# A change to a kernel

A Trainium2 kernel in raw Bass. Each change is traced through the code before it is run; then its result is given, and at the end why.

## The inputs

From the reference program:

~~~python
D_MODEL = 1024
BATCH = 1
SEQ = 256
DEPTH = 2
HEAD_DIM = 64
SB_HEADS = 4
NSA_HEADS = 8
NSA_GROUPS = 2
NSA_HPG = NSA_HEADS // NSA_GROUPS
NSA_BRANCHES = 3
MLA_HEADS = 4
MLA_NOPE = 64
MLA_ROPE = 32
MLA_V = 64
MLA_QK = MLA_NOPE + MLA_ROPE
MLA_Q_LORA = 256
MLA_KV_LORA = 128
ROPE_THETA = 10000.0
Q_BLOCK = 128
CMP_LEN = 32
CMP_STRIDE = 16
CMP_HIDDEN = 256
SEL_BLOCK = 64
SEL_TOPK = 16
N_LOCAL_BLOCKS = 2
WINDOW = 512
NUM_BUCKETS = 32
MAX_DISTANCE = 1024
N_MIXERS = 3
D_FF = 2816
N_EXPERTS = 8
TOP_K = 2
EXPERT_FF = 3584
N_DENSE_LAYERS = (DEPTH + 1) // 2
N_MOE_LAYERS = DEPTH // 2
EPS = 1e-6
NEG_INF = -1e30
FORCE = 1e30
SB_W = SB_HEADS * HEAD_DIM
NSA_QW = NSA_HEADS * HEAD_DIM
NSA_KVW = NSA_GROUPS * HEAD_DIM
IN_SPLITS = (SB_W, SB_W, SB_W,
             NSA_QW, NSA_KVW, NSA_KVW, NSA_KVW, NSA_KVW, NSA_KVW, NSA_KVW, NSA_HEADS * NSA_BRANCHES,
             MLA_Q_LORA, MLA_KV_LORA, MLA_ROPE,
             N_MIXERS * D_MODEL)
IN_COLS = sum(IN_SPLITS)
~~~

The reference program's inputs, by name, type and shape:

~~~text
x: float32 [1, 256, 1024]
rel_bias_table: float32 [32, 8]
mix_norm: float32 [2, 1024]
w_in: float32 [2, 1024, 5560]
b_gate: float32 [2, 3072]
sb_w_o: float32 [2, 256, 1024]
nsa_q_norm: float32 [2, 64]
nsa_k_norm: float32 [2, 3, 64]
nsa_cmp_pos: float32 [2, 2, 32, 64]
nsa_cmp_w1: float32 [2, 2, 2048, 256]
nsa_cmp_w2: float32 [2, 2, 256, 64]
nsa_w_o: float32 [2, 512, 1024]
mla_q_a_norm: float32 [2, 256]
mla_kv_a_norm: float32 [2, 128]
mla_w_uq: float32 [2, 256, 384]
mla_w_ukv: float32 [2, 128, 512]
mla_q_norm: float32 [2, 96]
mla_k_norm: float32 [2, 96]
mla_w_o: float32 [2, 256, 1024]
w_out: float32 [2, 1024, 1024]
ffn_norm: float32 [2, 1024]
dense_w_gate: float32 [1, 1024, 2816]
dense_w_up: float32 [1, 1024, 2816]
dense_w_down: float32 [1, 2816, 1024]
moe_router: float32 [1, 1024, 8]
moe_w_gate: float32 [1, 8, 1024, 3584]
moe_w_up: float32 [1, 8, 1024, 3584]
moe_w_down: float32 [1, 8, 3584, 1024]
~~~

## The kernel

This version passes the check below. Parts that the changes do not touch are left out, as marked.

~~~python
from contextlib import ExitStack
import concourse.bass as bass
from concourse import mybir
ALU = mybir.AluOpType
ACT = mybir.ActivationFunctionType
F32 = mybir.dt.float32
F32R = mybir.dt.float32r
U32 = mybir.dt.uint32
I32 = mybir.dt.int32
AX = mybir.AxisListType
P = 128
SEQ, D = 256, 1024
NT = SEQ // P
KD = D // P
DEPTH = 2
# ... lines 16 to 18 left out
SBQ, SBK, SBV = 0, 256, 512
NQ, KC, VC, KS, VS, KW, VW, NG = 768, 1280, 1408, 1536, 1664, 1792, 1920, 2048
CQ, CKV, KR, GATES = 2072, 2328, 2456, 2488
IN_COLS = 5560
# ... lines 23 to 28 stand in the diff
DENSE_GROUPS = [(f, min(512, FF_DENSE - f)) for f in range(0, FF_DENSE, 512)]
SLOT = 4096
RING = 4
MOE_RING = 6
# ... lines 33 to 41 left out
def bank_uses():
    turn, proj, score, outp = [], [], [], []
    for L in range(DEPTH):
        turn += [(L, "norm1", t, h) for t in range(NT) for h in range(2)]
        turn += [(L, "xt", t, b) for t in range(NT) for b in range(4)]
        turn += [(L, "kct")]
        turn += [(L, "mt", t, b) for t in range(NT) for b in range(2)]
        for j, (kind, i, r) in enumerate(JOBS):
            if j == FIRST_SPARSE[i]:
                turn += [(L, "pc", i, h) for h in range(2)]
            turn += [(L, "p", j)]
        turn += [(L, "merge", t, h) for t in range(NT) for h in range(2)]
# ... lines 54 to 61 stand in the diff
        score += [(L, "z", h) for h in range(4)] + [(L, "S", h) for h in range(4)]
        score += [(L, "sc", i) for i in range(NT)] + [(L, "s", j) for j in range(len(JOBS))]
        if L == 0:
            outp += [(L, "flip", h) for h in range(8)]
# ... lines 66 to 68 left out
    for order, banks in ((turn, (0, 1)), (proj, (2, 3)), (score, (4, 5)), (outp, (6, 7))):
        plan.update(pool_plan(order, banks))
    return plan
def weight_chunks():
    seq = []
    for L in range(DEPTH):
        seq += [(L, "in", c) for c in range(7)] + [(L, "small"), (L, "w1", 0), (L, "w1", 1)]
# ... lines 76 to 90 left out
PAIR = 2
SPLIT_BUFS = 3
PASSES_OF_RING = PAIR * len(EXPERT_CHUNKS) // MOE_RING
assert PASSES_OF_RING * MOE_RING == PAIR * len(EXPERT_CHUNKS) and DENSE_HALVES % SPLIT_BUFS == 0 and EXPERT_HALVES % SPLIT_BUFS == 0
# ... lines 95 to 101 stand in the diff
    chunk_no = {key: n for n, key in enumerate(chunk_seq)}
    slot_no = {key: n % RING for n, key in enumerate(chunk_seq)}
    with ExitStack() as ctx:
        def sb(name, shape, dt=F32):
            return ctx.enter_context(nc.sbuf_tensor(name, shape, dt))
        def sem(name):
            return ctx.enter_context(nc.semaphore(name))
        ps = ctx.enter_context(nc.psum_tensor("ps", [P, 8, 512], F32))
# ... lines 110 to 112 left out
        CMP0 = TMP0 + 1536
        MT0 = CMP0 + 768
        PROBST0 = MT0 + 2048
        PCT0 = PROBST0 + 1024
        arena_at = -(-nc.sbuf_base // 32) * 32
        arena = sb("arena", [P, PCT0 + 1024])
        proj = arena[:, PROJ0:BIAS0].rearrange("p (t n) -> p t n", t=NT)
# ... lines 120 to 125 stand in the diff
        def rounded(name, shape, at):
            return nc.alloc_sbuf_tensor_at(name, shape, F32R, offset=arena_at + 4 * at)
        w_hi = [rounded(f"w_hi{b}", [P, SLOT // 2], PROJ0 + b * (SLOT // 2)) for b in range(2)]
        w_lo = [rounded(f"w_lo{b}", [P, SLOT // 2], PROJ0 + SLOT + b * (SLOT // 2)) for b in range(2)]
        h_hi = rounded("h_hi", [P, KD, SEQ], PROJ0 + 2 * SLOT)
        h_lo = rounded("h_lo", [P, KD, SEQ], MT0)
        e_hi = rounded("e_hi", [P, KD, P], MT0)
        e_lo = rounded("e_lo", [P, KD, P], MT0 + 1024)
# ... lines 134 to 136 left out
        slot_order = [slot_no[DEPTH - 1, kind, k] for kind in ("wo", "wout") for k in range(2)] + [RING, RING + 1]
        assert sorted(slot_order) == list(range(MOE_RING))
        assert PROJ0 + 4 * SLOT <= MT0 and PROJ0 + 2 * SLOT + 2048 <= BIAS0
# ... lines 140 to 148 left out
        pcs = cmp_x[:, 0, 0:2, :].rearrange("p g (h n) -> p g h n", h=8)
# ... lines 150 to 153 left out
        ident = sb("ident", [P, P])
# ... lines 155 to 159 left out
        pos_rows = pcT[0:64, 1, :]
        rope_tmp = pcT[:, 0:4, :]
        flip = pcT[:, 4, :]
        gains = sb("gains", [P, 64])
        posT = sb("posT", [P, 4, 16])
        mla_gain = sb("mla_gain", [P, DEPTH, 2, MQ])
# ... lines 166 to 176 left out
        prob_sum = sb("prob_sum", [P, 3, 2])
        prec = sb("prob_scale", [P, 3, 2])
        ngate = sb("ngate", [P, NT, 24])
        cmax = sb("cmax", [P, 8])
# ... lines 181 to 188 stand in the diff
        xTf = xT[:, :, :].rearrange("p a b -> p (a b)")
        slots, comb = (xTf[:, o:o + NT * NS].rearrange("p (t e) -> p t e", t=NT) for o in (0, 64))
        route = xTf[:, 128:320].rearrange("p (v t e) -> p v t e", v=12, t=NT)
# ... lines 192 to 207 left out
        rvec = tmp[0:8, 0:512]
        onehot = tmp[0:33, 512:1024]
        bias_dram = nc.dram_tensor("bias_by_distance", (8, 512), F32, kind="Internal").ap()
        bank_full = [sem(f"bank{b}_full") for b in range(8)]
# ... lines 212 to 217 stand in the diff
        setup_pe, setup_dve = sem("setup_pe"), sem("setup_dve")
        sq_ready, sums_ready, rstd_ready, xn_ready = sem("sq_ready"), sem("sums_ready"), sem("rstd_ready"), sem("xn_ready")
        head_sq, head_sums, head_rstd, heads_normed = sem("head_sq"), sem("head_sums"), sem("head_rstd"), sem("heads_normed")
        cmp_x_ready = sem("cmp_x_ready")
        mla_in, mla_rope_in, mla_sq, mla_sums, mla_rstd, mla_ready = (
            sem("mla_in"), sem("mla_rope_in"), sem("mla_sq"), sem("mla_sums"), sem("mla_rstd"), sem("mla_ready"))
        ng_exp = sem("ng_exp")
        stick_out = sem("stick_out")
        keys_split = sem("keys_split")
        ch_ready, ch_exp, ch_act = sem("ch_ready"), sem("ch_exp"), sem("ch_act")
        ck_sums, ck_rstd, ck_ready = sem("ck_sums"), sem("ck_rstd"), sem("ck_ready")
        stick_z, stick_ln, stick_sp, stick_t, stick_w = (
            sem("stick_z"), sem("stick_ln"), sem("stick_sp"), sem("stick_t"), sem("stick_w"))
        cmp_s, cmp_e, cmp_p = sem("cmp_s"), sem("cmp_e"), sem("cmp_p")
        max_ready, exp_ready, probs_ready, pv_done = sem("max_ready"), sem("exp_ready"), sem("probs_ready"), sem("pv_done")
        gates_ready, merged, x_mixed = sem("gates_ready"), sem("merged"), sem("x_mixed")
        h_hi_ready, h_lo_ready = sem("h_hi_ready"), sem("h_lo_ready")
        hi_ready, lo_ready = sem("hi_ready"), sem("lo_ready")
        half_done = sem("half_done")
        silu_done, act_ready = sem("silu_done"), sem("act_ready")
        act_turned, a_hi_ready, a_lo_ready = sem("act_turned"), sem("a_hi_ready"), sem("a_lo_ready")
        x_dense = sem("x_dense")
        route_pe, route_dve, route_exp, routed = sem("route_pe"), sem("route_dve"), sem("route_exp"), sem("routed")
        now_ready, pick_ready = sem("now_ready"), sem("pick_ready")
        gathered, gains_applied, e_hi_ready, e_lo_ready = sem("gathered"), sem("gains_applied"), sem("e_hi_ready"), sem("e_lo_ready")
        put_turned, putT_ready = sem("put_turned"), sem("putT_ready")
        ye_ready, ye_copied, spread, added = sem("ye_ready"), sem("ye_copied"), sem("spread"), sem("added")
        x_final, out_done = sem("x_final"), sem("out_done")
        def bank(key):
            return uses[key][0]
        def bank_taken_over(pe, key):
            b, n = uses[key]
            if n > 0:
                pe.wait_ge(bank_free[b], n)
# ... lines 252 to 254 left out
        def bank_read(eng, key):
            b, n = uses[key]
            eng.wait_ge(bank_free[b], n + 1)
# ... lines 258 to 260 left out
        for n, key in enumerate(chunk_seq):
# ... lines 262 to 266 left out
        def expert_slot(n, k, w):
            o = slot_at[slot_order[n % MOE_RING]]
            return arena[:, o:o + k * w].rearrange("p (k w) -> p k w", k=k)
# ... lines 270 to 274 left out
        def slot_view(s, k, w):
            return arena[:, s * SLOT:s * SLOT + k * w].rearrange("p (k w) -> p k w", k=k)
        block = ctx.enter_context(nc.Block())
        @block.sync
        def _(sp):
            def rows(ap):
                return ap.rearrange("(k p) n -> p k n", p=P)
            def chunk_free(key):
                L, kind = key[0], key[1]
                if kind == "in":
                    bank_written(sp, (L, "proj", key[2], NT - 1))
                elif kind in ("small", "w1"):
                    bank_written(sp, (L, "c2"))
                elif kind == "wo":
                    bank_written(sp, (L, "y", NT - 1, 1, 2))
                elif kind == "wout":
# ... lines 291 to 298 stand in the diff
                full = slot_full[s]
                if kind == "in":
                    c0, w = CHUNKS[key[2]]
# ... lines 302 to 308 left out
                elif kind == "w1":
# ... lines 310 to 324 left out
                for dst, src in parts:
                    sp.dma_start(dst, src).then_inc(full, 16)
            def expert_loads(pair, first_expert, first=False):
                for o in range(PAIR):
                    for m, (kind, u) in enumerate(EXPERT_CHUNKS):
                        n = o * len(EXPERT_CHUNKS) + m
                        if not first or n >= MOE_RING:
                            sp.wait_ge(lo_ready, pair * (PAIR * EXPERT_HALVES) + (DENSE_HALVES + 2 * (n - MOE_RING + 1)))
                        elif n == 0:
                            bank_written(sp, (DEPTH - 1, "y", NT - 1, 1, 2))
                        elif n == 2:
                            bank_written(sp, (DEPTH - 1, "out", NT - 1, 1))
                        elif n == 4:
                            bank_read(sp, (DEPTH - 1, "out", NT - 1, 1))
                        e = first_expert + o
                        one = slice(e, e + 1) if first else bass.ds(e, 1)
# ... lines 341 to 344 left out
                        sp.dma_start(expert_slot(n, *chunk_shape(kind, 512)),
                                     src.rearrange("e (k p) n -> p (e k) n", p=P)).then_inc(slot_full[slot_order[n % MOE_RING]], 16)
            expert_loads(0, 0, first=True)
            with sp.Fori(1, PAIRS) as pair:
                expert_loads(pair, pair * PAIR)
            sp.wait_ge(routed, 2)
            crowded = sp.value_load(flag_i[0:1, 0:1], min_val=0, max_val=1)
            with sp.If(crowded > 0):
                with sp.Fori(PAIRS, 2 * PAIRS) as pair:
                    expert_loads(pair, pair * PAIR - N_EXPERTS)
            sp.wait_ge(x_final, 1)
            sp.dma_start(out[0].rearrange("(t p) d -> p t d", p=P), x[:, :, :]).then_inc(out_done, 16)
            sp.wait_ge(out_done, 16)
        @block.gpsimd
        def _(pool):
            g = [0]
            def link(ins):
                g[0] += 1
                ins.then_inc(g_done, 1)
                pool.wait_ge(g_done, g[0])
            link(nc.gpsimd.memset(gain_rows, 0.0))
            link(nc.gpsimd.memset(table[32:64, :], NEG))
            link(nc.gpsimd.memset(ident[:, :], 0.0))
            link(nc.gpsimd.affine_select(out=ident[:, :], in_=ident[:, :], compare_op=ALU.not_equal, fill=1.0,
# ... lines 369 to 391 left out
            nc.gpsimd.memset(cmp_x[:, :, 2, :], 0.0).then_inc(consts_ready, 1)
            def inverse_norm(s, n, done):
                link(nc.gpsimd.tensor_scalar(s, s, 1.0 / n, EPS, ALU.mult, ALU.add))
                w = s.shape[-1]
                nc.gpsimd.tensor_tensor(s, s, mhalf[0:s.shape[0], 0:w], ALU.pow).then_inc(done, 1)
            def residual_norm(N):
                for t in range(NT):
                    pool.wait_ge(sq_ready, NT * N + t + 1)
                    inverse_norm(ssum[:, t:t + 1], D, rstd_ready)
            for L in range(DEPTH):
# ... lines 402 to 411 left out
                inverse_norm(ksum[0:N_CMP, :], HD, ck_rstd)
                residual_norm(2 * L + 1)
            bank_read(pool, (DEPTH - 1, "out", NT - 1, 1))
# ... lines 415 to 420 left out
        def _(act_e):
            c = [0]
            def link(ins):
                c[0] += 1
                ins.then_inc(a_done, 1)
                act_e.wait_ge(a_done, c[0])
            act = nc.scalar.activation
# ... lines 428 to 434 stand in the diff
            act_e.dma_start(trig[:, :, :, :], a["rope_tables"]).then_inc(small_in, 16)
            act_e.dma_start(bgate[:, :], a["b_gate"].rearrange("l (c n) -> (l c) n", n=512)).then_inc(small_in, 16)
            act_e.dma_start(router[:, :, :], a["moe_router"][0].rearrange("(k p) e -> p k e", p=P)).then_inc(small_in, 16)
            act_e.wait_ge(g_done, 1)
            act_e.dma_start(gain_rows[G_MIX:G_MIX + 16, :], a["mix_norm"].rearrange("l (r c) -> (l r) c", c=P)).then_inc(small_in, 16)
            act_e.dma_start(gain_rows[G_FFN:G_FFN + 16, :], a["ffn_norm"].rearrange("l (r c) -> (l r) c", c=P)).then_inc(small_in, 16)
            for L in range(DEPTH):
                r = G_LAYER + L * G_PER_LAYER
                for half in (0, HD):
                    act_e.dma_start(gain_rows[r + G_Q:r + G_Q + 1, half:half + HD], a["nsa_q_norm"][L:L + 1, :]).then_inc(small_in, 16)
                    act_e.dma_start(gain_rows[r + G_KCMP:r + G_KCMP + 3, half:half + HD], a["nsa_k_norm"][L]).then_inc(small_in, 16)
                act_e.dma_start(gain_rows[r + G_QA:r + G_QA + 2, :], a["mla_q_a_norm"][L].rearrange("(r c) -> r c", c=P)).then_inc(small_in, 16)
# ... lines 447 to 473 stand in the diff
                    for c_ in range(1, N_MIX_CHUNKS):
                        bank_read(act_e, (L, "proj", c_, t))
                    if t == 1:
                        act_e.wait_ge(head_sums, NT * L + 1)
                    act(tmp[:, 0:1152], proj[:, t, NQ:NQ + 1152], ACT.Square).then_inc(head_sq, 1)
                    act(tmp[:, 1152:1536], proj[:, t, CQ:CQ + 384], ACT.Square).then_inc(head_sq, 1)
                for t in range(NT):
                    act(ngate[:, t, :], proj[:, t, NG:NG + 24], ACT.Exp, scale=-1.0).then_inc(ng_exp, 1)
                projection_out(L, 5, 0)
                for t in range(NT):
                    key = (L, "xt", t, 0)
                    read_out(key, xT[:, 0:4, P * t:P * t + P], ps[:, bank(key), :].rearrange("p (j q) -> p j q", j=4))
                projection_out(L, 6, 0)
                for t in range(NT):
                    key = (L, "uq", t)
                    read_out(key, mqk[:, t, 0:4, :], ps[:, bank(key), 0:384].rearrange("p (h d) -> p h d", h=4))
# ... lines 490 to 494 left out
                for t in range(NT):
                    act_e.wait_ge(mla_in, NT * L + t + 1)
                    bank_read(act_e, (L, "uq", t))
                    act_e.wait_ge(mla_rope_in, L + 1)
# ... lines 499 to 505 stand in the diff
                act_e.wait_ge(stick_z, L + 1)
                act_e.wait_ge(mla_sums, NT * L + NT)
                link(act(stick_tmp[:, :, :], stick, ACT.Abs))
                link(act(tmp, tmp, ACT.Exp, scale=-1.0))
                act(tmp, tmp, ACT.Ln, bias=1.0).then_inc(stick_ln, 1)
                for t in range(NT):
                    for b in range(2):
                        key = (L, "mt", t, b)
                        read_out(key, mT[0:MQ, 4 * b:4 * b + 4, P * t:P * t + P],
# ... lines 515 to 517 left out
                for i in range(NT):
                    act_e.wait_ge(cmp_s, NT * L + i + 1)
                    act(pcs[:, i, :, 0:N_CMP], pcs[:, i, :, 0:N_CMP], ACT.Exp).then_inc(cmp_e, 1)
# ... lines 521 to 524 left out
                for s in range(STEPS):
# ... lines 526 to 531 left out
                    if s in LATE_GATES and LATE_GATES[s][1] == 0:
                        projection_out(L, *LATE_GATES[s])
                for t in range(NT):
                    for c_ in range(N_MIX_CHUNKS, len(CHUNKS)):
                        bank_read(act_e, (L, "proj", c_, t))
                    act(proj[:, t, GATES:], proj[:, t, GATES:], ACT.Sigmoid).then_inc(gates_ready, 1)
                for t in range(NT):
                    for h in range(2):
                        key = (L, "merge", t, h)
                        read_out(key, hT[:, 4 * h:4 * h + 4, P * t:P * t + P],
                                 ps[:, bank(key), :].rearrange("p (j q) -> p j q", j=4))
                residual_squares(2 * L + 1)
            def job_exp(L, j):
# ... lines 545 to 550 left out
                for h in range(2):
                    act(v[:, h, :], v[:, h, :], ACT.Exp, bias=nmax[:, b, h:h + 1],
                        accum_out=prob_sum[:, b, h:h + 1]).then_inc(exp_ready, 1)
            def job_turned(L, j):
# ... lines 555 to 560 left out
                read_out(key, probsT[:, n % 2, 0:w], ps[:, bank(key), 0:w])
# ... lines 562 to 569 left out
            def split_normed(t, h):
                bank_read(act_e, (0, "norm2", t, h))
# ... lines 572 to 645 left out
        def _(dve):
            c = [0]
            V = nc.vector
            def link(ins):
                c[0] += 1
                ins.then_inc(v_done, 1)
                dve.wait_ge(v_done, c[0])
            def bc(ap, n):
                return ap.unsqueeze(len(ap.shape)).to_broadcast(list(ap.shape) + [n])
            def turned_with_gains(key, dst, col):
                bank_written(dve, key)
                k = dst.shape[1]
                V.tensor_tensor(dst, ps[:, bank(key), 0:k * P].rearrange("p (j q) -> p j q", j=k),
                                bc(gains[:, col:col + k], P), ALU.mult).then_inc(bank_free[bank(key)], 1)
            def residual_norm(L, which, col):
                N = 2 * L + (which == "norm2")
# ... lines 662 to 667 stand in the diff
            def projection_out(L, c_, t):
                c0, w = CHUNKS[c_]
# ... lines 670 to 679 stand in the diff
                V.tensor_reduce(sums[:, t, 18:19], tmp[:, 1152:1408], AX.X, ALU.add)
                V.tensor_reduce(sums[:, t, 19:20], tmp[:, 1408:1536], AX.X, ALU.add).then_inc(head_sums, 1)
                dve.wait_ge(head_rstd, NT * L + t + 1)
                q = proj[:, t, NQ:NQ + 512].rearrange("p (g r d) -> p g r d", g=2, r=4)
# ... lines 684 to 686 left out
                for c0, n, s0 in ((KS, 2, 12), (KW, 2, 16)):
                    v = proj[:, t, c0:c0 + n * HD].rearrange("p (h d) -> p h d", d=HD)
                    V.tensor_tensor(v, v, bc(sums[:, t, s0:s0 + n], HD), ALU.mult)
                V.tensor_scalar(proj[:, t, CQ:CQ + 256], proj[:, t, CQ:CQ + 256], sums[:, t, 18:19], None, ALU.mult)
                V.tensor_scalar(proj[:, t, CKV:CKV + P], proj[:, t, CKV:CKV + P], sums[:, t, 19:20], None,
                                ALU.mult).then_inc(heads_normed, 1)
            def turned_mixer_inputs(L, t):
# ... lines 694 to 697 left out
                V.tensor_scalar(xT[:, 4:8, q], ps[:, bank(key), :].rearrange("p (j q) -> p j q", j=4),
                                gains[:, g0 + G_Q:g0 + G_Q + 1], None, ALU.mult).then_inc(bank_free[bank(key)], 1)
# ... lines 700 to 702 left out
                for kv in range(2):
                    for g in range(2):
                        for par in range(2):
                            src = b[64 * g:64 * g + 64, (2 + kv) * P:(3 + kv) * P].rearrange("p (m j) -> p m j", j=2)
                            V.tensor_copy(cmp_x[64 * par:64 * par + 64, kv, g, 64 * t:64 * t + 64], src[:, :, par])
                if t == 0:
                    V.tensor_copy(cmp_x[:, :, 2, 0:16], posT[:, 2 * L:2 * L + 2, :])
                V.tensor_tensor(xT[:, 8:10, q], b[:, 0:2 * P].rearrange("p (j q) -> p j q", j=2),
                                bc(gains[:, g0 + G_KSEL:g0 + G_KSEL + 2], P), ALU.mult).then_inc(bank_free[bank(key)], 1)
                turned_with_gains((L, "xt", t, 3), xT[:, 10:13, q], g0 + G_QA)
            def latent_heads(L, t):
# ... lines 714 to 719 left out
                for w in range(2):
                    v = m[:, 4 * w:4 * w + 4, :]
                    gain = mla_gain[:, L, w, :].unsqueeze(1).to_broadcast([P, 4, MQ])
# ... lines 723 to 725 left out
                cos, sin = (trig[:, f, t, :].unsqueeze(1).to_broadcast([P, 8, 16]) for f in range(2))
# ... lines 727 to 733 left out
            def mixers(L):
                residual_norm(L, "norm1", G_MIX + KD * L)
                g0 = G_LAYER + L * G_PER_LAYER
                for c_ in range(N_MIX_CHUNKS):
                    projection_out(L, c_, 1)
                for t in range(NT):
                    bank_read(dve, (L, "proj", 4, t))
                    ins = V.tensor_copy(mqk[:, t, 4:8, HD:MQ], proj[:, t, KR:KR + 32].unsqueeze(1).to_broadcast([P, 4, 32]))
# ... lines 742 to 748 left out
                projection_out(L, 5, 1)
                for t in range(NT):
                    turned_mixer_inputs(L, t)
                projection_out(L, 6, 1)
                for t in range(NT):
                    latent_heads(L, t)
                for t in range(NT):
                    bank_read(dve, (L, "uq", t))
                    bank_read(dve, (L, "ukv", t))
# ... lines 758 to 765 stand in the diff
                link(V.reciprocal(ce[:, :, :], ce[:, :, :]))
                V.tensor_tensor(ch[:, :, :], ch[:, :, :], ce[:, :, :], ALU.mult).then_inc(ch_act, 1)
                for h in range(4):
                    key = (L, "z", h)
                    bank_written(dve, key)
                    V.scalar_tensor_tensor(out=stick[:, h, :], in0=ps[:, bank(key), 0:384], scalar=HD ** -0.5,
                                           in1=stick_mask[:, :], op0=ALU.mult, op1=ALU.add).then_inc(bank_free[bank(key)], 1)
                bank_read(dve, (L, "z", 2))
# ... lines 774 to 779 stand in the diff
                bank_read(dve, key)
                link(V.tensor_tensor(csq[0:N_CMP, :, :], ckv_c[0:N_CMP, 0:2, :], ckv_c[0:N_CMP, 0:2, :], ALU.mult))
                V.tensor_reduce(ksum[0:N_CMP, :], csq[0:N_CMP, :, :], AX.X, ALU.add).then_inc(ck_sums, 1)
# ... lines 783 to 789 stand in the diff
                    r = slice(64 * g, 64 * g + 64)
                    ins = V.tensor_scalar(kcT[r, g, 0:N_CMP], ps[r, bank(key), 0:N_CMP],
                                          gains[r, g0 + G_KCMP:g0 + G_KCMP + 1], None, ALU.mult)
# ... lines 793 to 801 left out
                bank_read(dve, (L, "S", 2))
                bank_read(dve, (L, "S", 3))
                dve.sem_inc(stick_t, 1)
                if L == 0:
                    for h in range(8):
                        key = (0, "flip", h)
                        bank_written(dve, key)
                        V.tensor_copy(bias[:, h, :], ps[:, bank(key), 0:384]).then_inc(bank_free[bank(key)], 1)
                    for h in (6, 7):
                        bank_read(dve, (0, "flip", h))
                for i in range(NT):
                    key = (L, "sc", i)
                    bank_written(dve, key)
                    s = pcs[:, i, :, 0:N_CMP]
                    k0 = 31 + P * (1 - i)
                    V.scalar_tensor_tensor(out=s, in0=ps[:, bank(key), 0:P].rearrange("p (h n) -> p h n", h=8)[:, :, 0:N_CMP],
                                           scalar=HD ** -0.5, in1=bias[:, :, k0:k0 + 16 * (N_CMP - 1) + 1:16],
                                           op0=ALU.mult, op1=ALU.add).then_inc(bank_free[bank(key)], 1)
                    bank_read(dve, key)
                    link(V.tensor_reduce(cmax[:, :], s, AX.X, ALU.max))
                    V.tensor_tensor(s, s, bc(cmax[:, :], N_CMP), ALU.subtract).then_inc(cmp_s, 1)
# ... lines 823 to 827 left out
                    V.tensor_tensor(s, s, bc(csum[:, :], N_CMP), ALU.mult).then_inc(cmp_p, 1)
                for s in range(STEPS):
# ... lines 830 to 836 left out
                    if s in LATE_GATES and LATE_GATES[s][1] == 1:
                        projection_out(L, *LATE_GATES[s])
                for t in range(NT):
                    dve.wait_ge(gates_ready, NT * L + t + 1)
                    for h in range(2):
                        to = xn[:, t, 512 * h:512 * h + 512]
                        for m in range(3):
                            key = (L, "y", t, h, m)
                            gate = proj[:, t, GATES + D * m + 512 * h:GATES + D * m + 512 * h + 512]
# ... lines 846 to 848 left out
                            bank_read(dve, key)
# ... lines 850 to 861 left out
            def job_scores(L, j):
# ... lines 863 to 870 left out
                if kind == "mla":
                    add = causal[:, k0:SEQ].unsqueeze(1).to_broadcast([P, 2, nk])
                    scale = MQ ** -0.5
                else:
                    add = bias[:, r:8:4, k0:SEQ]
# ... lines 876 to 894 left out
            def compressed_turned(L, i):
                for h in range(2):
# ... lines 897 to 900 left out
                    V.tensor_copy(pcT[0:N_CMP, 4 * h:4 * h + 4, :],
                                  ps[0:N_CMP, bank(key), :].rearrange("p (h q) -> p h q", h=4)).then_inc(bank_free[bank(key)], 1)
# ... lines 903 to 990 left out
            def pick_tokens(it, first=False):
# ... lines 992 to 994 left out
                V.tensor_copy(now[:, 0:2], slots[:, :, bass.ds(it, 1)].rearrange("p t o -> p (t o)"))
                V.tensor_copy(now[:, 2:4], comb[:, :, bass.ds(it, 1)].rearrange("p t o -> p (t o)")).then_inc(now_ready, 1)
# ... lines 997 to 1001 left out
            ffn_gain = G_FFN + KD * (DEPTH - 1)
            def gathered_out(it):
                for h in range(2):
                    dve.wait_ge(gathered, it * 2 + (h + 1))
                    V.tensor_tensor(gathered_f[h].rearrange("p (j s) -> p j s", j=4),
                                    ps[:, 6 + h, :].rearrange("p (j s) -> p j s", j=4),
                                    bc(gains[:, ffn_gain + 4 * h:ffn_gain + 4 * h + 4], P), ALU.mult).then_inc(gains_applied, 1)
# ... lines 1009 to 1044 left out
        def _(pe):
            mm, turn = nc.tensor.matmul, nc.tensor.transpose
            def done(ins, key):
                ins.then_inc(bank_full[bank(key)], 1)
# ... lines 1049 to 1057 stand in the diff
                    ins = turn(ps[:, bank(key), P * j:P * j + P], xn[:, t, P * (4 * h + j):P * (4 * h + j + 1)], ident[:, :])
                done(ins, key)
            def turned_norm(L, which):
                N = 2 * L + (which == "norm2")
                for t in range(NT):
                    pe.wait_ge(xn_ready, NT * N + t + 1)
                    for h in range(2):
                        turn_residual((L, which, t, h), t, h)
            def project(L, c, t):
                c0, w = CHUNKS[c]
                key = (L, "proj", c, t)
                bank_taken_over(pe, key)
                weights_landed(pe, (L, "in", c))
                if c == 0:
                    for h in range(2):
                        bank_read(pe, (L, "norm1", t, h))
                wv = slot_view(slot_of((L, "in", c)), KD, w)
                b = ps[:, bank(key), 0:w]
                gate = c >= N_MIX_CHUNKS
                for k in range(KD):
                    ins = mm(b, hT[:, k, P * t:P * t + P], wv[:, k, :], start=(k == 0), stop=(k == KD - 1 and not gate))
                if gate:
                    row = 6 * L + c - N_MIX_CHUNKS
                    ins = mm(b, ident[0:12, row:row + 1].to_broadcast([12, P]), bgate[0:12, :], start=False, stop=True)
                done(ins, key)
            def turn_mixer_inputs(L, t):
                pe.wait_ge(heads_normed, NT * L + t + 1)
                p = proj[:, t, :]
# ... lines 1086 to 1089 left out
                for b, group in enumerate(sources):
                    key = (L, "xt", t, b)
                    bank_taken_over(pe, key)
                    for j, src in enumerate(group):
                        ins = turn(ps[:, bank(key), P * j:P * j + P], src, ident[:, :])
                    done(ins, key)
            def latent_up(L, t):
                small = slot_view(slot_of((L, "small")), 1, 1536)[:, 0, :]
                bank_read(pe, (L, "xt", t, 3))
                weights_landed(pe, (L, "small"))
                key = (L, "uq", t)
                bank_taken_over(pe, key)
                for k in range(2):
                    ins = mm(ps[:, bank(key), 0:384], xT[:, 10 + k, P * t:P * t + P], small[:, 384 * k:384 * k + 384],
                             start=(k == 0), stop=(k == 1))
                done(ins, key)
                key = (L, "ukv", t)
                bank_taken_over(pe, key)
                done(mm(ps[:, bank(key), :], xT[:, 12, P * t:P * t + P], small[:, 768:1280], start=True, stop=True), key)
            def compress_hidden(L):
                key = (L, "c1")
                bank_taken_over(pe, key)
                for t in range(NT):
                    bank_read(pe, (L, "xt", t, 2))
# ... lines 1114 to 1124 stand in the diff
                small = slot_view(slot_of((L, "small")), 1, 1536)[:, 0, :]
                bank_taken_over(pe, key)
                pe.wait_ge(ch_act, L + 1)
                for kv in range(2):
                    for g in range(2):
                        o = (2 * kv + g) * HD
                        for hc in range(2):
                            w = 1280 + P * kv + HD * hc
                            ins = mm(ps[0:N_CMP, bank(key), o:o + HD], ch[:, 2 * kv + hc, N_CMP * g:N_CMP * g + N_CMP],
                                     small[:, w:w + HD], start=(hc == 0), stop=(hc == 1))
                done(ins, key)
            def job_scores(L, j):
# ... lines 1137 to 1139 left out
                bank_taken_over(pe, key)
                for h in range(2):
                    o = ps[:, bank(key), h * nk:h * nk + nk]
                    if kind == "mla":
                        ins = mm(o, mT[0:MQ, 2 * r + h, P * i:P * i + P], mT[0:MQ, 4 + 2 * r + h, 0:nk], start=True, stop=True)
                    else:
                        row = (8 if kind == "sel" else 9) + 2 * h
                        ins = mm(o, xT[:, 4 + r, P * i:P * i + P], xT[:, row, 0:nk], start=True, stop=True)
                done(ins, key)
            def job_turn(L, j):
# ... lines 1150 to 1153 left out
                bank_taken_over(pe, key)
                pe.wait_ge(probs_ready, n + 1)
                for c in range(2 * (i + 1)):
                    ins = turn(ps[:, bank(key), P * c:P * c + P], probs[:, n % 3, P * c:P * c + P], ident[:, :])
                done(ins, key)
            def compressed_turn(L, i):
                pe.wait_ge(cmp_p, NT * L + i + 1)
                for half in range(2):
                    key = (L, "pc", i, half)
                    bank_taken_over(pe, key)
                    for h in range(4):
                        ins = turn(ps[0:N_CMP, bank(key), P * h:P * h + P], pcs[:, i, 4 * half + h, 0:N_CMP], ident[:, :])
                    done(ins, key)
            def job_value(L, j):
# ... lines 1168 to 1170 left out
                if kind != "win":
                    bank_taken_over(pe, key)
                bank_read(pe, (L, "p", j))
                if kind == "win" and r == 0:
                    for h in range(2):
                        bank_read(pe, (L, "pc", i, h))
                for h in range(2):
                    o = ps[64 * h:64 * h + 64, bank(key), 0:P]
                    for kc in range(i + 1):
                        if kind == "mla":
                            v = mv[:, kc, 2 * r + h, :]
                        else:
                            v0 = (VS if kind == "sel" else VW) + HD * h
                            v = proj[:, kc, v0:v0 + HD]
                        c = h * (i + 1) + kc
                        ins = mm(o, v, probsT[:, n % 2, P * c:P * c + P], start=(kind != "win" and kc == 0),
                                 stop=(kind == "mla" and kc == i))
                    if kind == "win":
                        ins = mm(o, ckv_c[0:N_CMP, 2 + h, :], pcT[0:N_CMP, 4 * h + r, :], start=False, stop=True)
                ins.then_inc(pv_done, 1)
            def mixers(L):
                turned_norm(L, "norm1")
                for c in range(6):
                    for t in range(NT):
                        project(L, c, t)
                for t in range(NT):
                    turn_mixer_inputs(L, t)
                for t in range(NT):
                    project(L, 6, t)
                for t in range(NT):
                    latent_up(L, t)
                compress_hidden(L)
# ... lines 1203 to 1217 stand in the diff
                done(turn(ps[:, bank(key), 0:N_CMP], ckv_c[0:N_CMP, 0:2, :].rearrange("p g d -> p (g d)"),
                          ident[0:N_CMP, 0:N_CMP]), key)
                for t in range(NT):
                    pe.wait_ge(mla_ready, NT * L + t + 1)
                    for b in range(2):
                        key = (L, "mt", t, b)
                        bank_taken_over(pe, key)
                        for j in range(4):
                            ins = turn(ps[0:MQ, bank(key), P * j:P * j + P], mqk[:, t, 4 * b + j, :], ident[:, :])
                        done(ins, key)
                pe.wait_ge(stick_sp, L + 1)
                for h in range(4):
                    key = (L, "S", h)
                    bank_taken_over(pe, key)
                    b = ps[:, bank(key), :]
                    mm(b[:, 0:SEQ], tri_ge[:, :], stick_tmp[:, h, 0:SEQ], start=True, stop=False)
                    mm(b[:, P:SEQ], ones[:, :], stick_tmp[:, h, SEQ:SEQ + P], start=False, stop=True)
                    done(mm(b[:, SEQ:SEQ + P], tri_ge[:, :], stick_tmp[:, h, SEQ:SEQ + P], start=True, stop=True), key)
                if L == 0:
                    pe.wait_ge(bias_in, 16)
                    for h in range(8):
                        key = (0, "flip", h)
                        bank_taken_over(pe, key)
                        done(mm(ps[:, bank(key), 0:384], flip, bias[:, h, :], start=True, stop=True), key)
                bank_read(pe, (L, "kct"))
                pe.wait_ge(keys_split, L + 1)
                for i in range(NT):
                    key = (L, "sc", i)
                    bank_taken_over(pe, key)
                    for h in range(8):
                        g, r = h // 4, h % 4
                        ins = mm(ps[:, bank(key), 16 * h:16 * h + N_CMP], xT[:, 4 + r, P * i:P * i + P],
                                 kcT[:, g, 0:N_CMP], start=True, stop=True)
                    done(ins, key)
                pe.wait_ge(stick_w, L + 1)
                for hp in range(2):
                    key = (L, "sbo", hp)
                    bank_taken_over(pe, key)
                    for a_ in range(2):
# ... lines 1257 to 1259 left out
                        mm(o[:, 0:SEQ], proj[:, 0, v0:v0 + HD], stick[:, h, 0:SEQ], start=True, stop=False)
                        ins = mm(o[:, P:SEQ], proj[:, 1, v0:v0 + HD], stick[:, h, SEQ:SEQ + P], start=False, stop=True)
                    ins.then_inc(stick_out, 1)
                for t in range(NT):
                    for b in range(2):
                        bank_read(pe, (L, "mt", t, b))
                for s in range(STEPS):
# ... lines 1267 to 1276 left out
                    if s in LATE_GATES:
                        project(L, *LATE_GATES[s])
                for r in (2, 3):
                    bank_read(pe, (L, "nsao", NT - 1, r))
# ... lines 1281 to 1283 left out
                for t in range(NT):
                    for h in range(2):
                        for m, ks in enumerate(((0, 1), (2, 3, 4, 5), (6, 7))):
                            key = (L, "y", t, h, m)
                            bank_taken_over(pe, key)
                            for k in ks:
                                ins = mm(ps[:, bank(key), :], yT[:, k, P * t:P * t + P],
                                         wo[k // 4][:, k % 4, 512 * h:512 * h + 512], start=(k == ks[0]), stop=(k == ks[-1]))
                            done(ins, key)
# ... lines 1293 to 1299 left out
                for t in range(NT):
                    for h in range(2):
                        bank_read(pe, (L, "merge", t, h))
                    for h in range(2):
                        key = (L, "out", t, h)
                        bank_taken_over(pe, key)
# ... lines 1306 to 1391 left out
            mm(ps[:, 1, 16:24], ones[:, :], sel[:, 1, :], start=False, stop=True).then_inc(route_pe, 1)
# ... lines 1393 to 1471 left out
~~~

## The check

Each version is built for the chip and then run in the instruction-level simulator with its race detector on. The run must end, and the outputs must be finite and agree with the reference within bounds. A version can fail by a data race, a semaphore race, a deadlock, NaN or inf, wrong values, a read of memory that it has not written, or a refusal by the build. The simulator fills memory that was never written with NaN and refuses most reads of bytes that still belong to an earlier tile.

## Change 1, to the kernel above

~~~diff
--- before.py
+++ after.py
@@ -23,6 +23,7 @@
 CHUNKS = [(c, min(512, GATES - c)) for c in range(0, GATES, 512)] + [(c, 512) for c in range(GATES, IN_COLS, 512)]
 N_MIX_CHUNKS = 5
 N_CMP = 15
+CMP_ROWS = 2 * 16 + N_CMP
 MQ = 96
 FF_DENSE, FF_EXPERT, N_EXPERTS = 2816, 3584, 8
 EXPERT_UNITS = FF_EXPERT // 512
@@ -54,8 +55,7 @@
         turn += [(L, "norm2", t, h) for t in range(NT) for h in range(2)]
         proj += [(L, "proj", c, t) for c in range(7) for t in range(NT)]
         proj += [(L, w, t) for t in range(NT) for w in ("uq", "ukv")]
-        proj += [(L, "c1"), (L, "c2")]
-        proj += [(L, "proj", 7, t) for t in range(NT)]
+        proj += [(L, "c1"), (L, "c1t")] + [(L, "proj", 7, t) for t in range(NT)] + [(L, "c2")]
         proj += [(L, "proj", *LATE_GATES[s]) for s in sorted(LATE_GATES)]
         proj += [(L, "y", t, h, m) for t in range(NT) for h in range(2) for m in range(3)]
         proj += [(L, "out", t, h) for t in range(NT) for h in range(2)]
@@ -95,7 +95,7 @@
 G_MIX, G_FFN, G_LAYER = 0, DEPTH * KD, 2 * DEPTH * KD
 G_Q, G_KCMP, G_KSEL, G_KWIN, G_QA, G_KVA, G_PER_LAYER = 0, 1, 2, 3, 4, 6, 7
 G_ROWS = G_LAYER + DEPTH * G_PER_LAYER
-SMALL_IN = 16 * (9 + 8 * DEPTH)
+SMALL_IN = 16 * (8 + 8 * DEPTH)
 def trunk(nc, a, out):
     uses = bank_uses()
     chunk_seq = weight_chunks()
@@ -120,6 +120,7 @@
         bias = arena[:, BIAS0:TMP0].rearrange("p (h k) -> p h k", h=8)
         tmp = arena[:, TMP0:CMP0]
         cmp_x = arena[:, CMP0:MT0].rearrange("p (v g n) -> p v g n", v=2, g=3)
+        cmp_tokens = arena[:, CMP0:MT0].rearrange("p (v n) -> p v n", v=2)
         mT = arena[:, MT0:PROBST0].rearrange("p (h q) -> p h q", h=8)
         probsT = arena[:, PROBST0:PCT0].rearrange("p (b n) -> p b n", b=2)
         pcT = arena[:, PCT0:].rearrange("p (h q) -> p h q", h=8)
@@ -181,8 +182,9 @@
         csum = sb("csum", [P, 8])
         valid = sb("valid", [P, NT])
         early = yT[:, :, :].rearrange("p a b -> p (a b)")
-        ch_raw, ch, ce = (early[:, o:o + 4 * n].rearrange("p (f n) -> p f n", f=4) for o, n in ((0, 45), (180, 30), (300, 30)))
+        ch_raw, ch, ce = (early[:, o:o + 4 * n].rearrange("p (f n) -> p f n", f=4) for o, n in ((0, 48), (192, 30), (312, 30)))
         ckv_c = cmp_x[0:16, 1, 0:2, :].rearrange("p g (f d) -> p (g f) d", f=2)
+        c1_rows = early[0:CMP_ROWS, 1024:1536]
         csq = early[0:16, 512:640].rearrange("p (g d) -> p g d", g=2)
         kcT = sb("kcT", [P, 2, 16])
         NS = 2 * N_EXPERTS + 1
@@ -212,6 +214,7 @@
         bank_free = [sem(f"bank{b}_free") for b in range(8)]
         slot_full = [sem(f"slot{s}_full") for s in range(MOE_RING)]
         small_in = sem("small_in")
+        x_in = sem("x_in")
         consts_ready = sem("consts_ready")
         bias_out, bias_in = sem("bias_out"), sem("bias_in")
         v_done, a_done, g_done = sem("vector_done"), sem("scalar_done"), sem("gpsimd_done")
@@ -291,8 +294,11 @@
                     bank_written(sp, (L, "out", NT - 1, 1))
                 else:
                     sp.wait_ge(lo_ready, 2 * DENSE_CHUNKS.index((kind, key[2])) + 2)
+            sp.dma_start(x[:, :, :], a["x"][0].rearrange("(t p) d -> p t d", p=P)).then_inc(x_in, 16)
             for n, key in enumerate(chunk_seq):
                 L, kind = key[0], key[1]
+                if n == 1:
+                    sp.wait_ge(small_in, SMALL_IN)
                 if n >= RING:
                     chunk_free(chunk_seq[n - RING])
                 s = n % RING
@@ -428,7 +434,6 @@
             def read_out(key, dst, src):
                 bank_written(act_e, key)
                 nc.scalar.copy(dst, src).then_inc(bank_free[bank(key)], 1)
-            act_e.dma_start(x[:, :, :], a["x"][0].rearrange("(t p) d -> p t d", p=P)).then_inc(small_in, 16)
             act_e.dma_start(table[0:32, :], a["rel_bias_table"]).then_inc(small_in, 16)
             act_e.dma_start(onehot, a["bucket_onehot"]).then_inc(small_in, 16)
             act_e.dma_start(pos_rows, a["nsa_cmp_pos"].rearrange("l k (m j) d -> (l k m) (j d)", j=2)).then_inc(small_in, 16)
@@ -447,27 +452,29 @@
                 act_e.dma_start(gain_rows[r + G_KVA:r + G_KVA + 1, :], a["mla_kv_a_norm"][L:L + 1, :]).then_inc(small_in, 16)
                 act_e.dma_start(mla_gain[:, L, 0, :], a["mla_q_norm"][L].partition_broadcast(P)).then_inc(small_in, 16)
                 act_e.dma_start(mla_gain[:, L, 1, :], a["mla_k_norm"][L].partition_broadcast(P)).then_inc(small_in, 16)
-            act_e.wait_ge(setup_dve, 1)
-            act_e.dma_start(bias_dram, rvec).then_inc(bias_out, 16)
-            act_e.wait_ge(bias_out, 16)
-            toeplitz = bass.AP(bias_dram.tensor, 0, [[1, P], [512, 8], [1, 384]])
-            act_e.dma_start(bias, toeplitz).then_inc(bias_in, 16)
             def residual_squares(N):
                 for t in range(NT):
                     if N == 0:
-                        act_e.wait_ge(small_in, SMALL_IN)
+                        act_e.wait_ge(x_in, 16)
                     elif N % 2:
                         bank_read(act_e, (N // 2, "out", t, 0))
                         bank_read(act_e, (N // 2, "out", t, 1))
                     else:
                         act_e.wait_ge(x_dense, t + 1)
                     act(xn[:, t, :], x[:, t, :], ACT.Square, accum_out=ssum[:, t:t + 1]).then_inc(sq_ready, 1)
+            residual_squares(0)
+            act_e.wait_ge(setup_dve, 1)
+            act_e.dma_start(bias_dram, rvec).then_inc(bias_out, 16)
+            act_e.wait_ge(bias_out, 16)
+            toeplitz = bass.AP(bias_dram.tensor, 0, [[1, P], [512, 8], [1, 384]])
+            act_e.dma_start(bias, toeplitz).then_inc(bias_in, 16)
             def projection_out(L, c, t):
                 c0, w = CHUNKS[c]
                 key = (L, "proj", c, t)
                 read_out(key, proj[:, t, c0:c0 + w], ps[:, bank(key), 0:w])
             def mixers(L):
-                residual_squares(2 * L)
+                if L > 0:
+                    residual_squares(2 * L)
                 for c_ in range(N_MIX_CHUNKS):
                     projection_out(L, c_, 0)
                 for t in range(NT):
@@ -499,7 +506,9 @@
                     act_e.wait_ge(*((head_sums, NT * L + NT) if t == 0 else (mla_sums, NT * L + 1)))
                     act(tmp[:, 0:768], mqk[:, t, :, :].rearrange("p h d -> p (h d)"), ACT.Square).then_inc(mla_sq, 1)
                 key = (L, "c1")
-                read_out(key, ch_raw[:, :, :], ps[:, bank(key), 0:180].rearrange("p (f n) -> p f n", f=4))
+                read_out(key, c1_rows, ps[0:CMP_ROWS, bank(key), :])
+                key = (L, "c1t")
+                read_out(key, ch_raw[:, :, 0:CMP_ROWS], ps[:, bank(key), 0:192].rearrange("p (f n) -> p f n", f=4)[:, :, 0:CMP_ROWS])
                 act_e.wait_ge(ch_ready, L + 1)
                 act(ce[:, :, :], ch[:, :, :], ACT.Exp, scale=-1.0).then_inc(ch_exp, 1)
                 projection_out(L, 7, 0)
@@ -662,6 +671,8 @@
                 for t in range(NT):
                     dve.wait_ge(rstd_ready, NT * N + t + 1)
                     V.tensor_scalar(xn[:, t, :], x[:, t, :], ssum[:, t:t + 1], None, ALU.mult).then_inc(xn_ready, 1)
+                if N == 0:
+                    setup()
                 for t in range(NT):
                     for h in range(2):
                         turned_with_gains((L, which, t, h), hT[:, 4 * h:4 * h + 4, P * t:P * t + P], col + 4 * h)
@@ -670,10 +681,12 @@
                 key = (L, "proj", c_, t)
                 bank_written(dve, key)
                 V.tensor_copy(proj[:, t, c0:c0 + w], ps[:, bank(key), 0:w]).then_inc(bank_free[bank(key)], 1)
-            dve.wait_ge(setup_pe, 1)
-            link(V.tensor_copy(gains[:, :], ps[:, 6, 0:64]))
-            link(V.tensor_copy(posT[:, :, :].rearrange("p a b -> p (a b)"), ps[:, 6, P:P + 64]))
-            V.tensor_copy(rvec, ps[0:8, 7, :]).then_inc(setup_dve, 1)
+            def setup():
+                dve.wait_ge(setup_pe, 1)
+                link(V.tensor_copy(gains[:, :], ps[:, 6, 0:64]))
+                V.tensor_copy(posT[:, :, :].rearrange("p a b -> p (a b)"), ps[:, 6, P:P + 64])
+                dve.wait_ge(setup_pe, 2)
+                V.tensor_copy(rvec, ps[0:8, 7, :]).then_inc(setup_dve, 1)
             def head_norms(L, t):
                 dve.wait_ge(head_sq, 2 * (NT * L + t) + 2)
                 V.tensor_reduce(sums[:, t, 0:18], tmp[:, 0:1152].rearrange("p (h d) -> p h d", d=HD), AX.X, ALU.add)
@@ -758,8 +771,10 @@
                 link(V.tensor_copy(xT[64:P, 10:12, :], xT[64:P, 8:10, :]))
                 V.memset(xT[64:P, 8:10, :], 0.0)
                 V.memset(xT[0:64, 10:12, :], 0.0).then_inc(keys_split, 1)
-                bank_read(dve, (L, "c1"))
-                V.tensor_tensor(ch[:, :, :], ch_raw[:, :, 0:30], ch_raw[:, :, 30:31].to_broadcast([P, 4, 30]),
+                bank_read(dve, (L, "c1t"))
+                V.tensor_tensor(ch.rearrange("p f (g n) -> p f g n", g=2),
+                                ch_raw[:, :, 0:32].rearrange("p f (g n) -> p f g n", g=2)[:, :, :, 0:N_CMP],
+                                ch_raw[:, :, 32:33].unsqueeze(3).to_broadcast([P, 4, 2, N_CMP]),
                                 ALU.add).then_inc(ch_ready, 1)
                 dve.wait_ge(ch_exp, L + 1)
                 link(V.tensor_scalar(ce[:, :, :], ce[:, :, :], 1.0, None, ALU.add))
@@ -774,6 +789,7 @@
                 bank_read(dve, (L, "z", 3))
                 link(V.tensor_copy(cmax[0:1, 0:1], ones[0:1, 0:1]))
                 dve.sem_inc(stick_z, 1)
+                projection_out(L, 7, 1)
                 key = (L, "c2")
                 bank_written(dve, key)
                 V.tensor_copy(ckv_c[0:N_CMP, :, :], ps[0:N_CMP, bank(key), 0:4 * HD].rearrange("p (f d) -> p f d", f=4)).then_inc(bank_free[bank(key)], 1)
@@ -783,7 +799,6 @@
                 dve.wait_ge(ck_rstd, L + 1)
                 V.tensor_tensor(ckv_c[0:N_CMP, 0:2, :], ckv_c[0:N_CMP, 0:2, :], bc(ksum[0:N_CMP, :], HD),
                                 ALU.mult).then_inc(ck_ready, 1)
-                projection_out(L, 7, 1)
                 key = (L, "kct")
                 bank_written(dve, key)
                 for g in range(2):
@@ -1049,9 +1064,8 @@
             pe.wait_ge(consts_ready, 1)
             pe.wait_ge(small_in, SMALL_IN)
             turn(ps[:, 6, 0:P], gain_rows, ident[:, :])
-            turn(ps[:, 6, P:P + 64], pos_rows, ident[0:64, 0:64])
+            turn(ps[:, 6, P:P + 64], pos_rows, ident[0:64, 0:64]).then_inc(setup_pe, 1)
             mm(ps[0:8, 7, :], table[0:33, 0:8], onehot, start=True, stop=True).then_inc(setup_pe, 1)
-            pe.wait_ge(setup_dve, 1)
             def turn_residual(key, t, h):
                 bank_taken_over(pe, key)
                 for j in range(4):
@@ -1114,11 +1128,17 @@
                 for kv in range(2):
                     weights_landed(pe, (L, "w1", kv))
                     w1 = slot_view(slot_of((L, "w1", kv)), 16, 256)
-                    for hc in range(2):
-                        o = (2 * kv + hc) * 45
-                        for c in range(16):
-                            ins = mm(ps[:, bank(key), o:o + 45], w1[:, c, P * hc:P * hc + P],
-                                     cmp_x[:, kv, :, c:c + 8 * (N_CMP - 1) + 1:8], start=(c == 0), stop=(c == 15))
+                    for c in range(16):
+                        ins = mm(ps[0:CMP_ROWS, bank(key), 256 * kv:256 * kv + 256], cmp_tokens[:, kv, c:c + 8 * (CMP_ROWS - 1) + 1:8],
+                                 w1[:, c, :], start=(c == 0), stop=(c == 15))
+                done(ins, key)
+            def compress_turn(L):
+                bank_read(pe, (L, "c1"))
+                key = (L, "c1t")
+                bank_taken_over(pe, key)
+                for f in range(4):
+                    ins = turn(ps[:, bank(key), 48 * f:48 * f + CMP_ROWS], c1_rows[:, P * f:P * f + P],
+                               ident[0:CMP_ROWS, 0:CMP_ROWS])
                 done(ins, key)
             def compress_out(L):
                 key = (L, "c2")
@@ -1203,15 +1223,17 @@
                 for t in range(NT):
                     bank_read(pe, (L, "xt", t, 0))
                 for h in range(4):
+                    if h == 2:
+                        compress_turn(L)
                     key = (L, "z", h)
                     bank_taken_over(pe, key)
                     r = slice(64 * (h % 2), 64 * (h % 2) + 64)
                     mm(ps[:, bank(key), 0:SEQ], xT[r, 2 + h // 2, 0:P], xT[r, h // 2, :], start=True, stop=True)
                     done(mm(ps[:, bank(key), SEQ:SEQ + P], xT[r, 2 + h // 2, P:SEQ], xT[r, h // 2, P:SEQ],
                             start=True, stop=True), key)
+                for t in range(NT):
+                    project(L, 7, t)
                 compress_out(L)
-                for t in range(NT):
-                    project(L, 7, t)
                 key = (L, "kct")
                 bank_taken_over(pe, key)
                 pe.wait_ge(ck_ready, L + 1)
~~~

### Trace

1. Hunks in order.
 - CMP_ROWS = 47.
 - Pool `proj` (banks 2, 3): `c1, c1t, proj 7 x2, c2`.
 - SMALL_IN counts 8 + 8*DEPTH.
 - `cmp_tokens` is a flat view of cmp_x. `ch_raw` is 4x48 and `ch`, `ce` move to 192 and 312. `c1_rows` is early 1024:1536.
 - New semaphore `x_in`. SP loads x and waits for small_in before chunk 1.
 - ACT: x load removed, `residual_squares(0)` ahead of the setup_dve wait, c1 and c1t read out.
 - DVE: `setup()` inside the first residual_norm, `ch` from c1t, `projection_out(L, 7, 1)` before c2.
 - PE: setup_pe incremented twice, setup_dve wait removed, c1 with tokens stationary, `compress_turn` before z2, project 7 before compress_out.

2. Bank plan. Per layer `proj` has 14 projections and 4 latent uses (indices 0 to 17). Then c1 is 18, c1t 19, proj 7 t0 20, proj 7 t1 21, c2 22. With banks taken in turn, layer 0 has c1 on 2, c1t on 3, proj 7 on 2 and 3, c2 on 2. PE issues c1, z0, z1, c1t, z2, z3, proj 7 t0, t1, c2, which is the list's order. The layer now holds one more use, so layer 1 starts on the other bank. The printed users go through `bank(key)` and its count. `pool_plan` itself is left out.

3. Small-input count. ACT keeps table, onehot, pos_rows, trig, bgate, router and two gain loads, which is 8. Each layer adds 2x2 + 1 + 1 + 2 = 8. The total is 24 DMAs, 384, equal to SMALL_IN. Both PE and SP wait for the full total, as the Trainium skill's DMA page requires, since an intermediate count does not say which bytes landed. x has its own semaphore with one DMA and the wait `act_e.wait_ge(x_in, 16)`.

4. Which waits vanish on ACT? SMALL_IN is no longer awaited before the squares. The square reads only x, covered by x_in. DVE reads mla_gain and trig after `setup()`, whose setup_pe wait follows PE's `pe.wait_ge(small_in, SMALL_IN)`. Whether hidden `gain_rows` shares bytes with xn cannot be read here; nothing printed says so.

5. Start-up cycle? SP loads x; ACT squares and increments sq_ready; the pool makes rstd; DVE writes xn and only then waits setup_pe. PE reaches the setup transposes after consts_ready and small_in alone, increments setup_pe, then waits xn_ready. DVE runs setup, which releases ACT's setup_dve wait. No edge runs from setup_dve back to rstd in printed code; part of the pool body is left out. SP's wait at n == 1 depends on ACT's DMAs, which need only g_done 1.

6. Setup banks. DVE waits 1, then reads bank 6 while PE may write bank 7. The banks differ, so there is no collision. Both bank-6 transposes are complete when the second increments, since TensorE completes matmuls in program order (the Trainium skill, TensorE). DVE waits 2 before bank 7. May PE reuse banks 6 and 7 too early now that its setup_dve wait is gone? The first printed `outp` use is flip. It follows `pe.wait_ge(bias_in, 16)`, which follows ACT's setup_dve wait, hence `rvec`'s copy and the copies before it in DVE's strict FIFO. That closes it.

7. `posT` lost its link. Its reader is DVE's `V.tensor_copy(cmp_x[:, :, 2, 0:16], posT...)`. Between them stands the chain of rvec's setup_dve increment, ACT's wait, ACT's head_sq, and `dve.wait_ge(head_sq, ...)`. `gains` keeps its link before turned_with_gains. rvec in tmp is read by the DMA that ACT awaits with bias_out before its next square into tmp.

8. Compression indices. cmp_tokens has 384 columns per kv. c = 15 reaches 15 + 8*46 = 383, the last one. Rows 0 to 14 are group 0 and rows 16 to 30 group 1. Row 32 starts at 256 and reads posT's 16 columns. Rows 15 and 31 mix neighbouring groups but are never used. Rows 33 to 46 read posT's tail and zeros from `memset(cmp_x[:, :, 2, :], 0.0)`. All is written and finite.

9. c1 matmul: stationary [128, 47], moving w1[:, c, :] of 256 columns, output 47 x 256, twice, filling 512 fp32, one bank. The second kv's start clears the whole bank's bits, but kv 0 has finished its 16 trips, and only bits are cleared. Column 256kv + 128hc becomes f = 2kv + hc in compress_turn, as before.

10. c1t: four [47, 128] transposes land at 48f, 47 columns each. Column 48f + 47 is unwritten. Does ACT read it? The source is cut with `[:, :, 0:CMP_ROWS]`, so no, and ch_raw's column 47 is not read by DVE either: `0:32` is viewed as 2x16 and cut to 15, and 32 is the position row. `ch` has shape [P, 4, 2, 15], with 30 = 2*15 in the group order compress_out uses (`N_CMP * g`). The operands have three free dimensions, which fits the three-pattern layout the skill gives for this instruction if the partition is apart; the skill does not spell that out.

11. Bytes in early: ch_raw 0:192, ch 192:312, ce 312:432, csq 512:640, c1_rows 1024:1536. They are disjoint. c1_rows lies on yT's blocks 4 and 5. The attention outputs come later in PE's stream than compress_turn, the only reader. Layer 1's write follows layer 0's y matmuls through the residual.

12. Deadlock around z? DVE waits c1t before reading any z. z0 and z1 take banks 4 and 5; z2 needs z0 read. compress_turn is issued at h == 2, ahead of z2's bank wait, and itself needs only ACT's c1 copy and bank 3's earlier use. So DVE gets c1t, makes ch, awaits ACT's exp, then drains z. This closes on `if h == 2`.

13. proj 7 before c2. t0 needs bank 2, freed by ACT's c1 copy; t1 needs bank 3, freed by c1t. c2 needs proj 7 t0 read, and ACT's `projection_out(L, 7, 0)` follows Exp, before stick_z. DVE reads t1, then c2, matching PE. Are weights for in 7 held behind c2? Chunks 0 to 9 of layer 0 are in 0-6, small, w1 x2. If in 7 is number 10, its slot waits on chunk 6 (proj 6 written), not on small. The tail of weight_chunks is left out.

14. CMP data reuse: ckv_c overwrites cmp_x after c2 is written, hence after c1's reads in PE order. w1's slots free on c2, still after c1.

15. Weighing: no fault follows from printed lines. The riskiest access is c1t's reordered bank and DVE wait, closed by compress_turn's place before z2. Residual risk lies in hidden aliases of gain_rows, the pool plan and the chunk order. The forecast is a pass.

Verdict before the run: it passes the check (chance of passing: 83 in 100).

### Result

The version passed the check.

## Why change 1 passed

A near version deadlocked:

~~~text
DeadlockException: Deadlock detected!
simulate(): machine quiescent with 44 timeline(s) still parked — deadlock:
  core 0 I-1084: parked on SemWait { wait: SyncWait { sync_type: semaphore, id: 103, ant_name: Some("bank3_full"), wait_mode: sem_ge_imm, wait_value: Some(10), wait_reg: None }, receive_overhead_ns: 8 }
  core 0 I-2960: parked on SemWait { wait: SyncWait { sync_type: semaphore, id: 111, ant_name: Some("bank3_free"), wait_mode: sem_ge_imm, wait_value: Some(10), wait_reg: None }, receive_overhead_ns: 7 }
[cut]
~~~

From that version to this one:

~~~diff
--- before.py
+++ after.py
@@ -1224,4 +1224,6 @@
                     bank_read(pe, (L, "xt", t, 0))
                 for h in range(4):
+                    if h == 2:
+                        compress_turn(L)
                     key = (L, "z", h)
                     bank_taken_over(pe, key)
@@ -1230,5 +1232,4 @@
                     done(mm(ps[:, bank(key), SEQ:SEQ + P], xT[r, 2 + h // 2, P:SEQ], xT[r, h // 2, P:SEQ],
                             start=True, stop=True), key)
-                compress_turn(L)
                 for t in range(NT):
                     project(L, 7, t)
~~~

The fragile point is the order of `compress_turn(L)` among the z scores. On DVE, `bank_read(dve, (L, "c1t"))` stands before `ch`, the `ch_exp` wait and the loop that reads z. So DVE frees no z bank until PE has made c1t and ACT has copied it. The score pool has banks 4 and 5: with turns taken, z2 needs z0 read (`bank4_free` at 1). `if h == 2: compress_turn(L)` puts c1t before that wait. c1t itself needs only `bank_read(pe, (L, "c1"))`, served by ACT's copy, and bank 3's earlier reader.

In the near version `compress_turn(L)` stood after the loop. PE would stop at z2, waiting for DVE; DVE waits for c1t, which PE has not issued.

The message fits layer 0. c1t is index 19 of its pool, the tenth use of bank 3. I-1084's `bank3_full` at 10 is likely ACT's `read_out` of c1t, and I-2960's `bank3_free` at 10 likely DVE's `bank_read`. PE's own wait is in the cut part, so its place is likely.

The deciding rule comes from the code: each engine meets its waits in the order written, and two engines may not each wait on work that the other has queued behind its own wait. The message fits it.

On a chip. No chip run of this version is shown, and a pass in the simulator leaves that open.

The trace in hindsight. The forecast was right. Step 12 decided it: it names z2's need for z0's read, DVE's c1t wait ahead of every z, and closes on `if h == 2`, which is the line the near version lacks. Recounted and found correct: 24 DMAs and 384, pool indices 18 to 22, column 383, the ranges in `early` (fp32 columns, which step 11 calls bytes), blocks 4 and 5. Step 2's bank turns rested on the left-out `pool_plan`; bank 3 at value 10 agrees with them. Steps 4, 5 and 13 rested partly on left-out lines (`gain_rows`, the pool body, the chunk order); the pass settles these doubts for the simulator.

To carry over. When a change inserts a PSUM stage into a stream, check that its producer is issued before any bank wait that can be released only by an engine already waiting for that stage.
